# A change to a kernel

A Trainium2 kernel in raw Bass. Each change is traced through the code before it is run; then its result is given, and at the end why.

## The inputs

From the reference program:

~~~python
D_MODEL = 1024
BATCH = 1
SEQ = 1024
DEPTH = 1
DEC_BATCH = 8
DEC_SEQ = 1
PAST_LEN = 8192
PAGE_SIZE = 128
MIX_WIDTH = D_MODEL
SSM_WIDTH = MIX_WIDTH // 2
CONV_WIDTH = MIX_WIDTH - SSM_WIDTH
SSM_GROUP = 16
N_SSM_GROUPS = SSM_WIDTH // SSM_GROUP
SSM_STATE = 64
CONV_K = 3
CONV_HEADS = 8
D_FF = 2816
IN_PROJ_WIDTH = SSM_WIDTH + 3 * CONV_WIDTH
EPS = 1e-6
DT_MIN = 1e-3
DT_MAX = 1e-1
kernel_name = "hymba_s5_shortconv_macaron_step"
~~~

The reference program's inputs, by name, type and shape:

~~~text
x_prompt: float32 [1, 1024, 1024]
x_sample: float32 [8, 1, 1024]
state_ssm_re: float32 [1, 8, 32, 64]
state_ssm_im: float32 [1, 8, 32, 64]
state_conv: float32 [1, 8, 2, 512]
ffn1_norm: float32 [1, 1024]
ffn1_w_gate: float32 [1, 1024, 2816]
ffn1_w_up: float32 [1, 1024, 2816]
ffn1_w_down: float32 [1, 2816, 1024]
mix_norm: float32 [1, 1024]
w_in: float32 [1, 1024, 2048]
ssm_lambda_re: float32 [1, 32, 64]
ssm_lambda_im: float32 [1, 32, 64]
ssm_log_dt: float32 [1, 32]
ssm_b_re: float32 [1, 32, 64, 16]
ssm_b_im: float32 [1, 32, 64, 16]
ssm_c_re: float32 [1, 32, 16, 64]
ssm_c_im: float32 [1, 32, 16, 64]
ssm_d: float32 [1, 512]
ssm_w_glu: float32 [1, 512, 512]
ssm_b_glu: float32 [1, 512]
conv_w: float32 [1, 3, 512]
w_out: float32 [1, 1024, 1024]
ffn2_norm: float32 [1, 1024]
ffn2_w_gate: float32 [1, 1024, 2816]
ffn2_w_up: float32 [1, 1024, 2816]
ffn2_w_down: float32 [1, 2816, 1024]
final_norm: float32 [1024]
~~~

## The kernel

This version passes the check below. Parts that the changes do not touch are left out, as marked.

~~~python
from contextlib import ExitStack
import numpy as np
import concourse.bass as bass
from concourse import mybir
F32 = mybir.dt.float32
F32R = mybir.dt.float32r
ALU = mybir.AluOpType
ACT = mybir.ActivationFunctionType
P = 128
D = 1024
DC = D // P
SEQ = 1024
# ... lines 13 to 16 left out
TB = 3
# ... lines 18 to 41 left out
        self.slot, self.before = slot, before
# ... lines 43 to 48 left out
    def weigh(name, slot, times=1):
        weights[name] = (slot, loaded[slot])
        loaded[slot] += times
    def add(name, slot, weighted=False, times=1, weights_in=None):
# ... lines 53 to 60 left out
    for j, slot in enumerate((1, 0, 2, 1)):
# ... lines 62 to 83 left out
UNITS, WEIGHTS = plan()
# ... lines 85 to 92 left out
TILES = TB * DC
# ... lines 94 to 194 left out
TILE_AFTER = [5 + 38 * n // TILES for n in range(TILES)]
ORDINARY_AFTER = [3 + 34 * n // TILES for n in range(TILES)]
def hybrid_trunk(nc, a, o):
    ctx = ExitStack()
    def sb(name, shape, dt=F32, stack=ctx):
        return stack.enter_context(nc.sbuf_tensor(name, shape, dt))
    def sem(name):
        return ctx.enter_context(nc.semaphore(name))
    def dram(name, shape):
        return nc.dram_tensor(name, shape, F32, kind="Internal").ap()
    with ctx:
# ... lines 206 to 224 left out
        S = sb("S", [P, NT])
# ... lines 226 to 396 left out
        AB = [[BANKS[0][:, 0:512], BANKS[0][:, 512:1024], BANKS[2][:, 0:512]],
              [BANKS[1][:, 0:512], BANKS[1][:, 512:1024], BANKS[2][:, 512:1024]]]
        DB = [ctx.enter_context(nc.psum_tensor(f"bank_down{b}", [P, 512], F32)) for b in range(2)]
# ... lines 400 to 406 left out
        banks_free = [sem("banks_free_0"), sem("banks_free_1")]
# ... lines 408 to 412 left out
        down_full = sem("down_full")
        down_free = sem("down_free")
# ... lines 415 to 525 left out
        def down_bank(d, t):
            if not (isinstance(d, int) and d in alone):
                return DB[t % 2], TILES * d + t - 1
            n = alone_order[t]
            if n in alone_order[:t]:
                last = max(i for i in range(t) if alone_order[i] == n)
                return (DB[n] if n < 2 else alone[d][n - 2][0]), TILES * d + last + 1
            return (DB[n], TILES * d + t - 1) if n < 2 else alone[d][n - 2]
# ... lines 534 to 548 left out
        def take(eng, unit, bank=0):
# ... lines 550 to 552 left out
        def last_tile(d):
            return TILES * (d + 1)
# ... lines 555 to 569 left out
        def _(sp):
# ... lines 571 to 661 left out
            sp.wait_ge(pair_full, TILES * PAIRS[0])
# ... lines 663 to 765 left out
        def _(pe):
# ... lines 767 to 774 left out
            def down_tile(d, par, tb, j):
# ... lines 776 to 781 left out
                else:
                    pe.wait_ge(down_free, free)
# ... lines 784 to 790 left out
            def down_block(d, par, tb):
                pe.wait_ge(h_ready, 3 * d + tb + 1)
                for j in range(DC):
                    down_tile(d, par, tb, j)
# ... lines 795 to 863 left out
            def keep_clock(bank, times):
                for n in range(times):
                    pe.transpose(bank[:, (n % 4) * P:(n % 4 + 1) * P], IDENT[:, :], IDENT[:, :])
            def x_transpose(s):
                pe.wait_ge(x_in[s], 16)
                for h in range(2):
                    if s > 0:
                        pe.wait_ge(xt_free, 2 * s + h - 1)
                    for c in range(4 * h, 4 * h + 4):
                        m = slice(c * P, (c + 1) * P)
                        if s < S8:
                            last = pe.transpose(DB[h][:, (c % 4) * P:(c % 4 + 1) * P], X[:, s, m], IDENT[:, :])
                        else:
                            last = pe.transpose(DB[h][:, (c % 4) * DEC:(c % 4 + 1) * DEC], XD[:, m], IDENT[0:DEC, 0:DEC])
# ... lines 878 to 891 left out
            def parameters():
                pe.wait_ge(par_set, 3)
                pe.wait_ge(xt_free, 2 * (S8 + 1))
                pe.transpose(DB[0][:, 0:96], PAR[:, :], IDENT[0:96, 0:96]).then_inc(par_full, 1)
                pe.wait_ge(c_in, 64)
                for ri in range(2):
                    if ri == 1:
                        pe.wait_ge(par_free, 1)
                    for q in range(4):
                        last = pe.transpose(DB[1 - ri][:, q * P:(q + 1) * P], CL[:, ri, q, :], IDENT[:, :])
                    last.then_inc(par_full, 1)
            keep_clock(AB[0][0], 20)
# ... lines 904 to 909 left out
            def pair_tile(p, n):
# ... lines 911 to 914 left out
                at = TILES * p + n
                if at >= 2:
                    pe.wait_ge(pair_free, at - 1)
                else:
                    pe.wait_ge(down_free, TILES * (DOWN1 + FO))
                hi, lo, _ = quarter(4 * p + q)
                out = DB[at % 2][:, 0:TW]
# ... lines 922 to 951 left out
            def ffn_passes(e):
                for g in range(2):
# ... lines 954 to 958 left out
                    for i, (n, half) in enumerate(PLAINS[g][1]):
# ... lines 960 to 964 left out
                        for c in range(4):
# ... lines 966 to 972 left out
                            if e == 0 and g == 0:
                                for n2 in range(TILES):
# ... lines 975 to 980 left out
                for t in range(FIRST[e] + 2, LAST_PASS[e] + 1):
                    p, g = divmod(t, 2)
                    for i, name in enumerate(ORDER):
# ... lines 984 to 987 left out
                            pe.wait_ge(xu_ready[u], 1 if e == 0 else 6 if u == T2 else 2)
                        for c in range(4):
                            m = slice(c * P, (c + 1) * P)
                            last = product3(BANK[g][bank][:, 0:TW], UH[k][:, m], UL[k][:, m], xh(e, u)[:, c], xl(e, u)[:, c],
                                            first and c == 0, final and c == 3)
                            if c == 3:
                                last.then_inc(products, 1)
                            if g == 0:
                                for n in range(TILES):
                                    if TILE_AFTER[n] == 4 * i + c:
                                        pair_tile(p - 1, n)
            def banks_of_ffn(e):
                pairs = LAST_PAIR[e] + 1
                pe.wait_ge(silu_done, 6 * pairs)
                pe.wait_ge(h_raw, 6 * pairs)
                pe.wait_ge(summed, sum_count(LAST_PASS[e], "C21"))
            ffn_passes(0)
            for n in range(TILES):
                tb, m = divmod(n, DC)
                pair_tile(LAST_PAIR[0], n)
                if (tb, m) == SUMS_AT[0]:
                    banks_of_ffn(0)
                if (tb, m) in SUMS_AT:
                    norm_sums(None, 1, (2 * SUMS_AT.index((tb, m)), 2 * SUMS_AT.index((tb, m)) + 1))
                if (tb, m) in ((1, 5), (2, 7)):
                    norm_spread(1, tb - 1)
            keep_clock(AB[0][0], 12)
            norm_sums(None, 1, (10, 11))
            keep_clock(AB[0][0], 8)
            project_two((UNITS[("u", 0)], UNITS[("u", 1)]), (WEIGHTS[("u", 0)], WEIGHTS[("u", 1)]), 1,
                        {(0, 1, 4): lambda: norm_spread(1, 2)})
            pe.wait_ge(pair_free, TILES * PAIRS[0])
            for j in range(2, WC):
                project(UNITS[("u", j)], WEIGHTS[("u", j)])
            pe.wait_ge(disc_p, 4)
            pe.wait_ge(tables_in, 48)
            for n in range(8):
                unit, b = UNITS[("tab", n // 3)], n % 3
                bank_wait(unit, b)
                for q in range(4):
                    i = 4 * n + q
                    last = pe.transpose(AB[unit.slot][b][:, q * P:(q + 1) * P], BS[:, i // 2, i % 2, :], IDENT[:, :])
                last.then_inc(banks_full[unit.slot], 1)
            for n in range(8, 12):
                unit, b = UNITS[("tab", n // 3)], n % 3
                bank_wait(unit, b)
                for q in range(4):
                    i = 4 * (n - 8) + q
                    for ri in range(2):
                        last = pe.matmul(AB[unit.slot][b][0:32, q * P:(q + 1) * P], BD[:, i, ri, :], CA[:, i, ri, 0:P],
                                         start=ri == 0, stop=ri == 1)
                last.then_inc(banks_full[unit.slot], 1)
            unit = UNITS["carried"]
            pe.wait_ge(carr_in, 48)
            bank_wait(unit, 2)
            for ri in range(2):
                last = pe.transpose(AB[unit.slot][0][:, ri * P:(ri + 1) * P], CARR[:, ri, :], IDENT[:, :])
            last.then_inc(banks_full[unit.slot], 3)
            unit = UNITS["buffer"]
            bank_wait(unit, 2)
            for j in range(WC):
                last = pe.transpose(AB[unit.slot][0][:, j * 16:(j + 1) * 16], CBUF[:, j * P:(j + 1) * P],
                                    IDENT[0:16, 0:16])
            last.then_inc(banks_full[unit.slot], 3)
            for c in range(WC):
                project(UNITS[("xc", c)], WEIGHTS[("xc", c)])
                project(UNITS[("gc", c)], WEIGHTS[("gc", c)], down=None if c == 0 else (DOWNC + c - 1, (c - 1) % 2))
                project(UNITS[("gb", c)], WEIGHTS[("gb", c)])
                if c == 0:
                    keep_clock(DB[0], 60)
                    pe.wait_ge(u_in, 16 * 10)
                    for n, items in enumerate(V_BANKS):
                        unit, b = UNITS[("v", n // 3)], n % 3
                        bank_wait(unit, b)
                        for q, i in enumerate(items):
                            ri, g = divmod(i, GP)
                            for g2 in range(2):
                                half = slice(g2 * NS, (g2 + 1) * NS)
                                last = pe.matmul(AB[unit.slot][b][half, q * YC:(q + 1) * YC], WT[:, g, ri, half],
                                                 U[:, 2 * g + g2, DEC:UC], start=True, stop=True)
# ... lines 1068 to 1076 stand in the diff
                pe.wait_ge(y_tab[j], 48)
                pe.wait_ge(cb_zero, 2 * j + 2)
                for b, items in enumerate(Y_BANKS):
                    bank_wait(unit, b)
                    for q, i in enumerate(items):
                        g = 8 * j + i
                        out = AB[unit.slot][b][:, q * YC:(q + 1) * YC]
                        pe.matmul(out, T0[:, g // 2, g % 2, :], U[:, g, 0:YC], start=True, stop=False)
                        pe.matmul(out, CB[:, g // 2, 0, g % 2, :], XS[:, g // 2, 0:YC], start=False, stop=False)
                        last = pe.matmul(out, CB[:, g // 2, 1, g % 2, :], XS[:, GP + g // 2, 0:YC], start=False, stop=True)
                    last.then_inc(banks_full[unit.slot], 1)
            unit = UNITS["states"]
            bank_wait(unit, 2)
            for ri in range(2):
                pe.transpose(AB[unit.slot][0][:, ri * P:(ri + 1) * P], DNEW[:, ri, :], IDENT[:, :])
                last = pe.transpose(AB[unit.slot][0][0:GP, (2 + ri) * P:(3 + ri) * P],
                                    XS[:, ri * GP:(ri + 1) * GP, DEC + NK], IDENT[:, :])
            last.then_inc(banks_full[unit.slot], 3)
            unit = UNITS["vout"]
            bank_wait(unit, 2)
            pe.wait_ge(conv_step, 10 * WC)
# ... lines 1098 to 1105 stand in the diff
                    pe.wait_ge(w_split[2], DOWNS + 1)
                pe.wait_ge(wo_ready, 2 * n + 1)
                pe.wait_ge(h_ready, 3 * (DOWNS + 2 * n + 1) + tb + 1)
                out, free = down_bank(d, DC * tb + m)
                if isinstance(free, Unit):
                    pe.wait_ge(banks_free[free.slot], free.full(2))
                else:
                    pe.wait_ge(down_free, free)
                block = slice(m * P, (m + 1) * P)
                pairs = [(WH[:, 2, block], WL[:, 2, block])] if n == 0 else []
                pairs += [(WOH[i][:, block], WOL[i][:, block]) for i in ((0,), (1, 2))[n]]
                for x, (hi, lo) in enumerate(pairs):
                    last = product3(out[:, 0:TW], hi, lo, HH[:, x, cols(tb)], HL[:, x, cols(tb)], x == 0, x == 1)
# ... lines 1119 to 1125 stand in the diff
                    for tb in range(TB):
                        for m in range(DC):
                            out_tile2(0, tb, m)
                    pe.wait_ge(down_free, TILES * DOWNS + 20)
                project(UNITS[("glu", j)], WEIGHTS[("glu", j)], ZH, ZL, WC, x_wait=zw if j == 0 else None)
            for tb in range(TB):
                for m in range(DC):
                    out_tile2(1, tb, m)
                    if (tb, m) in SUMS_AT:
                        norm_sums(UNITS[("glu", 3)], 2, (2 * SUMS_AT.index((tb, m)), 2 * SUMS_AT.index((tb, m)) + 1))
                    if (tb, m) in ((1, 5), (2, 7)):
                        norm_spread(2, tb - 1)
            pe.wait_ge(down_free, TILES * (DOWNS + 2))
            pe.wait_ge(banks_free[0], UNITS[("glu", 2)].full(2))
            pe.wait_ge(banks_free[1], UNITS[("glu", 3)].full(2))
            keep_clock(AB[0][0], 12)
            norm_sums(UNITS[("glu", 3)], 2, (10, 11))
            keep_clock(AB[0][0], 8)
            ffn_passes(1)
            p = LAST_PAIR[1]
            def out_tile(n):
                s = OUT_ORDER[n]
                if n == 0:
                    banks_of_ffn(1)
                if n >= 3:
                    pe.wait_ge(out_done, n - 2)
                pe.wait_ge(pair_free, TILES * p + DC * (n // 3 + 1))
                m = NK if s < S8 else DEC
                for c in range(DC):
                    last = pe.transpose(OB[n % 3][c // 4][0:m, (c % 4) * P:(c % 4 + 1) * P],
                                        HT[:, c, s * NK:s * NK + m], IDENT[:, :])
                last.then_inc(out_full, 1)
            for n in range(TILES):
                pair_tile(p, n)
                if n in (10, 12, 14):
                    out_tile(n // 2 - 5)
                if n in (18, 20, 22):
                    out_tile(n // 2 - 6)
            for n in range(6, S8 + 1):
                out_tile(n)
        @block.scalar
        def _(act):
            def split_hi(slot, n, k=DC, unit=None, down=None):
                act.wait_ge(raw_full[slot], (n + 1) * 16)
                if unit is not None:
                    act.wait_ge(banks_full[unit.slot], unit.full(2))
                if down is not None:
                    act.wait_ge(down_full, last_tile(down))
                act.activation(WH[:, slot, 0:k * P], RAW[:, slot, 0:k * P], ACT.Copy).then_inc(w_hi[slot], 1)
            def h_hi(d, par, tb, wait, reuse=True):
                act.wait_ge(*wait)
                if reuse and not (isinstance(d, int) and d < 2):
                    act.wait_ge(down_full, TILES * (d - 1))
                act.activation(HH[:, par, cols(tb)], T[:, cols(tb)], ACT.Copy).then_inc(hi_done, 1)
            def upper(k, i):
                tb, c = divmod(i, DC)
                act.wait_ge(xn_tmp, XN * k + i + 1)
                act.activation(XH[:, c, cols(tb)], ring(i), ACT.Copy).then_inc(xn_hi, 1)
            def spread(n, columns, src):
                act.wait_ge(spread_full, n + 1)
                act.activation(R[:, columns], src, ACT.Copy).then_inc(spread_free, 1)
            def x_upper(i, u):
                act.wait_ge(xn_tmp, 2 * XN + i + 1)
                act.activation(xh(1, u)[:, i % 4], x_raw(i), ACT.Copy).then_inc(xu_hi, 1)
            def unit_hi(t, k):
                e, n = stage(t)
                slot = slot_of(t, k)
                if k in (A11, A12):
                    if n == 1:
                        act.wait_ge(plain_in[k], 16 * (e + 1))
                    else:
                        act.wait_ge(a_in[k], 16 * loads_count(t, k))
                    src = UR[slot]
                elif k in (A21, A22):
                    act.wait_ge(a_in[k], 16 * loads_count(t, k))
                    src = AST[k - 2]
                else:
                    act.wait_ge(s_made, made_count(t, k))
                    src = UR[k]
                if slot_free(t, slot) is not None:
                    act.wait_ge(products, slot_free(t, slot))
                act.activation(UH[slot][:, :], src[:, :], ACT.Copy).then_inc(u_hi, 1)
            def norm(k, d, free_unit):
                def squares(tb, first, last):
                    for c in range(first, last):
                        i = DC * tb + c
                        if k == 1:
                            act.wait_ge(pair_free, TILES * LAST_PAIR[0] + DC * tb + c + 1)
                        else:
                            act.wait_ge(down_free, TILES * d + DC * tb + c + 1)
# ... lines 1216 to 1388 left out
            def ffn_passes(e):
                for t in range(FIRST[e] + 2, LAST_PASS[e] + 1):
# ... lines 1391 to 1414 left out
                    else:
                        act.wait_ge(pair_full, TILES * p)
# ... lines 1417 to 1455 left out
            act.wait_ge(down_full, TILES * (DOWN1 + FO))
# ... lines 1457 to 1503 left out
            act.wait_ge(pair_full, TILES * PAIRS[0])
# ... lines 1505 to 1579 left out
            y3 = UNITS[("y", 3)]
# ... lines 1581 to 1587 left out
            for j in range(WC):
# ... lines 1589 to 1596 left out
                for tb in range(TB):
                    if j >= 2:
                        act.wait_ge(down_full, TILES * DOWNS + DC * (tb + 1))
# ... lines 1600 to 1657 left out
        def _(dve):
# ... lines 1659 to 1675 left out
            def add_tile(d, tb, j, scale):
                dve.wait_ge(down_full, TILES * d + DC * tb + j + 1)
# ... lines 1678 to 1683 left out
                ins.then_inc(down_free, 1)
# ... lines 1685 to 1804 left out
            def parameters():
                dve.wait_ge(par_full, 1)
                for n in range(3):
                    last = dve.tensor_copy(LRI[:, n, :], DB[0][:, 32 * n:32 * n + GP])
# ... lines 1809 to 1811 left out
                for ri in range(2):
                    dve.wait_ge(par_full, 2 + ri)
                    for g2 in range(2):
                        half = slice(g2 * NS, (g2 + 1) * NS)
                        src = DB[1 - ri][half, :].rearrange("p (g e c) -> p g e c", e=2, c=C16)[:, :, g2, :]
# ... lines 1817 to 1820 left out
            def x_tile(s):
                for h in range(2):
                    dve.wait_ge(xt_full, 2 * s + h + 1)
                    m = P if s < S8 else DEC
                    dve.tensor_copy(HT[:, 4 * h:4 * h + 4, s * P:s * P + m],
                                    DB[h][:, 0:4 * m].rearrange("p (c n) -> p c n", n=m)).then_inc(xt_free, 1)
# ... lines 1827 to 1865 left out
            def pair_add(p, n):
                tb, j = tile_of(p, n)
                at = TILES * p + n
                dve.wait_ge(pair_full, at + 1)
                ht = HT[:, j, block_cols(ffn_of(p), tb)]
                dve.scalar_tensor_tensor(ht, DB[at % 2][:, 0:TW], 0.5, ht, ALU.mult, ALU.add).then_inc(pair_free, 1)
# ... lines 1872 to 1919 left out
            def ffn_passes(e):
                for t in range(FIRST[e] + 2, LAST_PASS[e] + 1):
                    p, g = divmod(t, 2)
                    more = t < LAST_PASS[e]
                    if g == 1:
                        dve.wait_ge(pair_full, TILES * p)
                    for i, name in enumerate(ORDER):
                        if g == 0:
                            for n in range(TILES):
# ... lines 1929 to 2199 left out
            for n in range(4, TILES):
# ... lines 2201 to 2481 left out
~~~

## The check

Each version is built for the chip and then run in the instruction-level simulator with its race detector on. The run must end, and the outputs must be finite and agree with the reference within bounds. A version can fail by a data race, a semaphore race, a deadlock, NaN or inf, wrong values, a read of memory that it has not written, or a refusal by the build. The simulator fills memory that was never written with NaN and refuses most reads of bytes that still belong to an earlier tile. The race detector takes semaphore waits and drains, with what follows from them, as order. Queue order serves between TensorE's matmuls and transposes, except in the row-tile case below; on another engine it does not order a compute instruction's write after an earlier compute instruction's read, whatever the distance. It also counts as data races, when nothing orders them, two engines on one PSUM bank and 32-partition quadrant, reads included; two matmuls from different row tiles of one tiling mode into one bank and quadrant; and two Pool instructions in which different Q7 cores both read or both write the same 16 partitions, the cores being counted from each operand's start partition. A wait on an engine's compute instruction covers its earlier compute instructions. Most reads of SBUF or PSUM bytes last written under another tensor's name are refused, padding included.

## Change 1, to the kernel above

~~~diff
--- before.py
+++ after.py
@@ -1068,9 +1068,9 @@
                         last.then_inc(banks_full[unit.slot], 2 if n == len(V_BANKS) - 1 else 1)
             d = DOWNC + 3
             down_start(d)
-            down_block(d, d % 2, 0)
-            pe.wait_ge(down_free, TILES * d + DC)
-            keep_clock(DB[0], 20)
+            for tb in range(2):
+                down_block(d, d % 2, tb)
+            pe.wait_ge(down_free, TILES * d + 2 * DC)
             pe.wait_ge(scanned, 1)
             for j in range(WC):
                 unit = UNITS[("y", j)]
@@ -1098,8 +1098,7 @@
             for j in range(WC):
                 last = pe.transpose(AB[unit.slot][0][0:16, j * P:(j + 1) * P], VOUT[:, j, :], IDENT[:, :])
             last.then_inc(banks_full[unit.slot], 3)
-            for tb in range(1, TB):
-                down_block(d, d % 2, tb)
+            down_block(d, d % 2, 2)
             def out_tile2(n, tb, m):
                 d = DOWNS + n
                 if n == 0:
@@ -1119,7 +1118,7 @@
                 last.then_inc(down_full, 1)
             y3 = UNITS[("y", 3)]
             pe.wait_ge(banks_free[y3.slot], y3.full(2))
-            keep_clock(AB[y3.slot][2], 44)
+            keep_clock(AB[y3.slot][2], 72)
             zw = [(z_ready, 4), (z_ready, 8), (z_ready, 12)]
             for j in range(WC):
                 if j == WC - 1:
~~~

### Trace

1. Hunks in order.
   - Hunk A: `down_block(d, d % 2, 0)` becomes blocks 0 and 1. The wait on `down_free` rises from TILES*d+DC to TILES*d+2*DC, and `keep_clock(DB[0], 20)` goes. It touches the banks that `down_bank` picks, `down_full`, `down_free`, `h_ready` and HH/HL/HT.
   - Hunk B: the loop over blocks 1 and 2 after the "vout" unit becomes block 2 alone.
   - Hunk C: `keep_clock(AB[y3.slot][2], 44)` becomes 72. It touches one PSUM bank and IDENT, and no semaphore.

2. Tile counts. TILES is 3*8 = 24 and d is DOWNC+3. Before, tiles 0..7 ran, then y, states and vout, then tiles 8..23. Now tiles 0..15 run first and 16..23 later. Block order inside d is 0, 1, 2 both ways, so the n-th increment of `down_full` still belongs to the n-th tile. `add_tile` waits for 24d+8tb+j+1: tile 0 for 24d+1, tile 8 for 24d+9, tile 23 for 24d+24. The numbers keep their meaning.

3. Does a moved tile overwrite a bank still being read? For a d outside `alone`, `down_bank` gives `DB[t % 2]` and the wait 24d+t-1. Tile 0 waits for 24d-1, tile 8 for 24d+7, tile 9 for 24d+8 and tile 15 for 24d+14. Each value says that tile t-2 of the same bank was added. For a d in `alone` the function returns either a count or a Unit. Which d are in it is left out, but the bank and the wait both come from d and t, not from the place of the call. A dependence of a Unit on later y units cannot be seen.

4. Operands of the moved block. `down_block` waits `h_ready >= 3d+2` for tb=1 before reading HH and HL, so unready data is not read. Could that wait be unreachable now? Blocks of HH at parity d%2 come from producers whose lines are left out. The convolution inputs come from `xc`, `gc` and `gb` projections, all issued before this place; nothing printed makes block 1 depend on y.

5. Is the new `down_free` wait reachable? PE stops until 24d+16, so DVE must add tiles 8..15 before PE can issue any y matmul. If DVE put a y-dependent wait ahead of those adds, both would wait for ever. The DVE order at this place is left out. The printed DVE lines show `add_tile` waiting only on `down_full`, which PE supplies for tiles 8..15 before it blocks. PE's wait on `scanned` also follows, so a scan between the two groups of adds does not depend on that wait. No printed line closes a cycle; the question stays open as the main risk.

6. Lost waits. The removed `keep_clock(DB[0], 20)` only wrote scrap into DB[0] after the adds. Its removal takes no wait or increment away. The columns of its output that a later tile uses were overwritten by that tile's `start` product, so no reader loses data.

7. Tile 16, now after vout, waits in the two-bank case for 24d+15, which the earlier wait for 24d+16 already covers. It writes DB[0], whose tile 14 has been added. Between them PE works on the AB banks of the units, each behind `bank_wait`. `h_ready >= 3d+3` precedes block 2 as before. The increments of `down_full` reach 24(d+1) at the same point as before, just before `out_tile2`, so ACT waits on `last_tile(d)` see no earlier release.

8. The y path: for j=0..3, PE waits `y_tab[j] >= 48` and `cb_zero >= 2j+2` unchanged. HT columns of block 1 are added earlier. Could another reader want the old HT values? Down adds accumulate into the residual, and DVE keeps its own instruction order, so this adds no new order between DVE writes.

9. The long clock run: 72 transposes write columns (n % 4)*128, so at most 512 columns of `AB[y3.slot][2]`. n=0 writes 0:128, n=43 and n=71 write 384:512. The preceding `banks_free[y3.slot] >= y3.full(2)` closes the read by the y evacuator. The bank's next users are TensorE instructions, ordered by queue; IDENT is full size. A higher count adds no byte.

10. Weighing. Data order is closed for the moved tiles by the `down_free` value for t-2 and by `h_ready`. The riskiest new access is tile 8 of d before the y work; `pe.wait_ge(down_free, free)` closes it in the two-bank case. The fault that could be met first is a deadlock at `down_free >= 24d+16`, if DVE orders its adds behind y results, but no visible line establishes that. The forecast is a pass, with that reservation.

Verdict before the run: it passes the check (chance of passing: 62 in 100).

### Result

The version passed the check. It also gave the right result on a Trainium2 chip.

## Why change 1 passed

A near version failed with a data race:

~~~text
PsumBankConflict: PSUM bank conflict (core 0): PE WRITE(bank_pair0) and the earlier DVE READ(bank_pair0) both use PSUM bank 1, partitions 0-31, and nothing orders them: the earlier instruction is DVE instruction #1018 and engine PE is only synchronized with DVE instructions through #1015.
Prior Instruction I-20435 : DVE TensorTensor wait:S[down_full]>=183 out=[dt.float32@HT_set+6536:[[8256, 128], [1, 344]]] in=[dt.float32@bank_pair0_set+512:[[1024, 128], [1, 344]], dt.float32@HT_set+6536:[[8256, 128], [1, 344]]] op=AluOpType.add  update:S[down_free]++1
[cut]
~~~

From that version to this one:

~~~diff
--- before.py
+++ after.py
@@ -1071,4 +1071,5 @@
             for tb in range(2):
                 down_block(d, d % 2, tb)
+            pe.wait_ge(down_free, TILES * d + 2 * DC)
             pe.wait_ge(scanned, 1)
             for j in range(WC):
~~~

The easiest break was PE reusing a unit bank for y products while DVE still added a moved down tile out of it. `wait:S[down_full]>=183` fits `TILES * d + DC * tb + j + 1` with d=7, tb=1, j=6, and HT+6536 = 6*1032+344 agrees. That is tile 14 of block 1.

Its source is `bank_pair0` at +512. This fits `BANKS[0][:, 512:1024]`, so this down block also borrows unit banks through `alone`, not only `DB`. PE's following writes there are likely the y products.

In the near version PE knew DVE only through #1015, while the read is #1018. The only differing line is `pe.wait_ge(down_free, TILES * d + 2 * DC)`: 24*7+16 = 184. Tile 14's add raises `down_free` to 183, so 184 covers it and tile 15's. The replaced wait, 24*7+8 = 176, matched the single block then issued before y.

The skill's PSUM page states the rule: two engines on one bank and quadrant must be kept apart, reads included; the message shows the checker enforcing it. The pass shows DVE reaches 184 without y results; its order is left out of the print.

The trace in hindsight. No step identified the access that decided the case; step 5 examined the right wait only as a deadlock risk.

Step 7 is false: "It writes DB[0], whose tile 14 has been added". The near version's message places tile 14 in `bank_pair0` at +512. Step 7 also rests AB reuse on `bank_wait`, which did not cover that add in the near version. Step 10 carries this on: tile 8's `free` wait is not what protects the later y write; `down_free >= 184` is.

Step 3 rightly left `alone` open, and the message now shows borrowed banks for d=7. Steps 3, 4 and 5 rested partly on left-out lines. The pass settles step 5's deadlock doubt and the reachability of `h_ready` in step 4.

To carry over. When more tiles are moved ahead of work that reuses their borrowed PSUM banks, check that the wait before that work counts the reads of all moved tiles, and not only that each tile's own bank was free when it was written.
